# A change to a kernel

A Trainium2 kernel in raw Bass. Each change is traced through the code before it is run; then its result is given, and at the end why.

## The inputs

From the reference program:

~~~python
D_MODEL = 1024
BATCH = 1
SEQ = 256
DEPTH = 2
CHUNK = 64
RET_HEADS = 4
RET_QK_DIM = D_MODEL // RET_HEADS
RET_V_WIDTH = 2 * D_MODEL
RET_V_DIM = RET_V_WIDTH // RET_HEADS
CONV_WIDTH = D_MODEL
CONV_KERNEL = 31
N_BRANCHES = 2
IN_COLS = 2 * D_MODEL + 2 * RET_V_WIDTH + 2 * CONV_WIDTH + N_BRANCHES * D_MODEL
SPLITS = (
    D_MODEL,
    2 * D_MODEL,
    2 * D_MODEL + RET_V_WIDTH,
    2 * D_MODEL + 2 * RET_V_WIDTH,
    2 * D_MODEL + 2 * RET_V_WIDTH + CONV_WIDTH,
    2 * D_MODEL + 2 * RET_V_WIDTH + 2 * CONV_WIDTH,
)
D_FF = 2816
N_EXPERTS = 8
TOP_K = 2
EXPERT_D_FF = 1408
N_DENSE = (DEPTH + 1) // 2
N_MOE = DEPTH // 2
ROPE_BASE = 10000.0
EPS = 1e-6
kernel_name = "hybrid_retention_conformer_moe_trunk"
_drawn_inputs = setup_inputs
def setup_inputs(seed: int = 0) -> dict:
    key = jax.random.key(seed)
    ks = jax.random.split(key, 24)
    f32 = jnp.float32
    D = D_MODEL
    def nrm(k, shape, fan_in):
        return jax.random.normal(k, shape, f32) * (fan_in ** -0.5)
    def gain(k, shape):
        return 1.0 + 0.01 * jax.random.normal(k, shape, f32)
    def small(k, shape):
        return 0.01 * jax.random.normal(k, shape, f32)
    return {
        "x": jax.random.normal(ks[0], (BATCH, SEQ, D), f32),
        "mix_norm": gain(ks[1], (DEPTH, D)),
        "w_in": nrm(ks[2], (DEPTH, D, IN_COLS), D),
        "b_gate": small(ks[3], (DEPTH, N_BRANCHES * D)),
        "conv_w": nrm(ks[4], (DEPTH, CONV_KERNEL, CONV_WIDTH), CONV_KERNEL),
        "conv_b": small(ks[5], (DEPTH, CONV_WIDTH)),
        "conv_ln_g": gain(ks[6], (DEPTH, CONV_WIDTH)),
        "conv_ln_b": small(ks[7], (DEPTH, CONV_WIDTH)),
        "w_ret_o": nrm(ks[8], (DEPTH, RET_V_WIDTH, D), RET_V_WIDTH),
        "w_conv_o": nrm(ks[9], (DEPTH, CONV_WIDTH, D), CONV_WIDTH),
        "b_conv_o": small(ks[10], (DEPTH, D)),
        "w_out": nrm(ks[11], (DEPTH, D, D), D),
        "ffn_norm": gain(ks[12], (DEPTH, D)),
        "dense_w1": nrm(ks[13], (N_DENSE, D, D_FF), D),
        "dense_w3": nrm(ks[14], (N_DENSE, D, D_FF), D),
        "dense_w2": nrm(ks[15], (N_DENSE, D_FF, D), D_FF),
        "moe_router": nrm(ks[16], (N_MOE, D, N_EXPERTS), D),
        "moe_w1": nrm(ks[17], (N_MOE, N_EXPERTS, D, EXPERT_D_FF), D),
        "moe_w3": nrm(ks[18], (N_MOE, N_EXPERTS, D, EXPERT_D_FF), D),
        "moe_w2": nrm(ks[19], (N_MOE, N_EXPERTS, EXPERT_D_FF, D), EXPERT_D_FF),
        "final_norm": gain(ks[20], (D,)),
    }
def setup_inputs(seed=0):
    import zlib
    import numpy as np
    out = dict(_drawn_inputs(seed))
    spreads = {}
    factors = {'mix_norm': 2.778,
     'b_gate': 8.0,
     'conv_b': 3.845,
     'conv_ln_g': 16.241,
     'conv_ln_b': 16.316,
     'final_norm': 34.851,
     'b_conv_o': 6.692,
     'ffn_norm': 6.305}
    for name, (base, spread) in spreads.items():
        noise = np.random.default_rng([zlib.crc32(name.encode()), seed]).standard_normal(out[name].shape)
        drawn = base * np.exp(spread * noise) if base else spread * noise
        out[name] = __import__('jax').numpy.asarray(drawn.astype(out[name].dtype))
    for name, factor in factors.items():
        out[name] = (out[name] * factor).astype(out[name].dtype)
    return out
~~~

## The kernel

This version passes the check below. Parts that the changes do not touch are left out, as marked.

~~~python
from contextlib import ExitStack
import numpy as np
import concourse.bass as bass
from concourse import mybir
P = 128
D = 1024
T = 256
DEPTH = 2
KC = D // P
TT = T // P
HEADS = 4
QKD = D // HEADS
VW = 2 * D
VD = VW // HEADS
VC = VW // P
CHUNK = 64
TAPS = 31
PAD = TAPS - 1
DFF = 2816
NEXP = 8
EFF = 1408
EPS = 1e-6
UNIT = 8 * P
RING = 4
MG_TAPS = (5, 3, 4, 4, 4, 4, 3, 4, 3, 1, 1, 1, 1, 1, 1, 1)
RO_TAPS = (1, 2, 2, 3)
LN_MEAN, LN_CENTER, LN_VAR = 3, 5, 9
N_GLU, N_QK, N_V, N_G, N_MG, N_RO, N_CO, N_WO = 16, 16, 16, 16, 16, 16, 8, 8
GLU0 = 0
QK0 = GLU0 + N_GLU
V0 = QK0 + N_QK
G0 = V0 + N_V
MG0 = G0 + N_G
RO0 = MG0 + N_MG
TAIL0 = RO0 + N_RO
TAIL = [("co", 0), ("co", 1), ("co", 2)] + [u for c in range(N_CO - 3) for u in (("wo", c), ("co", c + 3))] + \
    [("wo", 5), ("wo", 6), ("wo", 7)]
MIXER_UNITS = TAIL0 + N_CO + N_WO
DENSE_CHUNKS = DFF // P
LAYER0 = (0, MIXER_UNITS + 3 * DENSE_CHUNKS)
UNITS = LAYER0[1] + MIXER_UNITS
STAGE_END = (MIXER_UNITS, LAYER0[1], UNITS)
ITEMS_MOST = NEXP + (2 * T) // (P + 1)
GROUPS = (3, 3, 3, 2)
assert sum(GROUPS) * P == EFF
BLOCKS = (("w1", 0), ("w3", 0), ("w1", 1), ("w3", 1), ("w2", 0), ("w1", 2), ("w3", 2), ("w2", 1),
          ("w1", 3), ("w3", 3), ("w2", 2), ("w2", 3))
NB = len(BLOCKS)
TURN_AFTER = (2, 4, 7, 10)
BIG = max(GROUPS) * D
LAST = min(GROUPS) * D
BIG_OF = {b: i for i, b in enumerate(b for b in BLOCKS if b[1] < 3)}
LAST_OF = {b: i for i, b in enumerate(b for b in BLOCKS if b[1] == 3)}
CHOSE_AT = 12
BRAW, BSPLIT = 4, 3
F32 = mybir.dt.float32
F32R = mybir.dt.float32r
U32 = mybir.dt.uint32
ALU = mybir.AluOpType
ACT = mybir.ActivationFunctionType
SCW = T + P
C_IDENT = 0
C_VEC = C_IDENT + P
VECS = ("mix", "convb", "lng", "lnb", "bga", "bgb", "bco", "ffn")
C_FIN = C_VEC + DEPTH * len(VECS) * KC
C_SM = C_FIN + KC
C_LATER = C_SM + 3 + NEXP
C_ONES = C_LATER
C_CW = C_ONES + P
C_ROUT = C_CW + DEPTH * KC * TAPS
C_TRI = C_ROUT + KC * NEXP
C_IOTA = C_TRI + P
C_COS = C_IOTA + P
C_SIN = C_COS + 2 * T
C_DEC = C_SIN + 2 * T
C_END = C_DEC + HEADS * SCW
def build(nc, xt, wts, big, last_group, consts, out):
    with ExitStack() as ctx:
        def sem(name):
            return ctx.enter_context(nc.semaphore(name))
        base = [nc.sbuf_base + (-nc.sbuf_base) % 64]
        places = {}
        def sb(name, shape, dt=F32, over=None, skip=0):
            size = 4 * int(np.prod(shape[1:]))
            if over is None:
                at = base[0]
                base[0] += size + (-size) % 64
                places[name] = (at, size)
            else:
                at, room = places[over]
                at += skip
                assert skip + size <= room, name
            return nc.alloc_sbuf_tensor_at(name, shape, dt, offset=at)
        x = sb("x", [P, KC, T])
        hnh = sb("hnh", [P, KC, T], F32R)
        hnl = sb("hnl", [P, KC, T], F32R)
        raw = sb("raw", [P, RING, UNIT])
        whi = sb("whi", [P, RING, UNIT], F32R)
        wlo = sb("wlo", [P, RING, UNIT], F32R)
        prob = sb("prob", [P, HEADS, SCW])
        rsq = sb("rsq", [P, 2, 4, T])
        q = sb("q", [P, HEADS, 2 * T])
        k = sb("k", [P, HEADS, 2 * T])
        v = sb("v", [P, HEADS, TT, VD])
        rh = sb("rh", [P, VC, T], F32R)
        g = sb("g", [P, VC, T])
        mga = sb("mga", [P, KC, T])
        mgb = sb("mgb", [P, KC, T])
        up = sb("up", [P, KC, PAD + T])
        cv = sb("cv", [P, KC, T])
        con = sb("con", [P, C_END])
        mtmp = sb("mtmp", [P, 2, T])
        itl_room = sb("itl_room", [P, 2, 3, P])
        small = sb("small", [P, 256])
        uh = sb("uh", [P, KC, T], F32R, over="q")
        ul = sb("ul", [P, KC, T], F32R, over="k")
        rl = sb("rl", [P, VC, T], F32R, over="v")
# ... lines 118 to 134 left out
        def across(first, size):
            places[first + "+"] = (places[first][0], size)
            return first + "+"
# ... lines 138 to 156 left out
        pa = [ctx.enter_context(nc.psum_tensor(f"pa{i}", [P, 512], F32)) for i in range(4)]
        pb = [ctx.enter_context(nc.psum_tensor(f"pb{i}", [P, 512], F32)) for i in range(4)]
# ... lines 159 to 163 left out
        before = con[:, C_TRI:C_TRI + P]
# ... lines 165 to 169 left out
        def vec(l, what, c):
            at = C_VEC + (l * len(VECS) + VECS.index(what)) * KC + c
            return con[:, at:at + 1]
        def tap(l, c, t):
            at = C_CW + (l * KC + c) * TAPS + t
            return con[:, at:at + 1]
# ... lines 176 to 178 left out
        hi_done, lo_done, unit_done = sem("hi_done"), sem("lo_done"), sem("unit_done")
# ... lines 180 to 198 left out
        lact, uh_done, ul_done = sem("lact"), sem("uh_done"), sem("ul_done")
        gated_done, mstep, mh_done, ml_done = sem("gated_done"), sem("mstep"), sem("mh_done"), sem("ml_done")
        fs_done, f32_done, fh_done, fl_done = sem("fs_done"), sem("f32_done"), sem("fh_done"), sem("fl_done")
        blanded = [sem(f"blanded{i}") for i in range(BRAW)]
# ... lines 203 to 210 left out
        FF = DENSE_CHUNKS
        H1, H3, Y = pa[0], pa[1], pa[2:4]
        SCAT = (pb[0], pb[1], pb[2], Y[0])
        UP_AT = [BLOCKS.index(("w1", i)) for i in range(4)]
        def block_source(e, j):
            b = BLOCKS[j]
            if b[1] < 3:
                return big[e, BIG_OF[b]], BIG
            return last_group[e, LAST_OF[b]], LAST
        def cols(j):
            return GROUPS[BLOCKS[j][1]] * D
        def n_items(eng):
            eng.wait_ge(plan_done, 1)
            return eng.value_load(plan[0:1, 0:1], min_val=NEXP, max_val=ITEMS_MOST)
# ... lines 225 to 229 left out
            def load(u, slot):
                sp.dma_start(raw[:, slot, :], wts[u]).then_inc(landed[slot], 16)
# ... lines 232 to 243 left out
            def load_item(i, e):
                for j in range(NB):
                    sp.wait_ge(lo_done, i * NB + (UNITS + j - BRAW + 1))
                    src, w = block_source(e, j)
                    sp.dma_start(braw[:, j % BRAW, 0:w], src).then_inc(blanded[j % BRAW], 16)
# ... lines 249 to 263 left out
        def _(pool):
            nc.gpsimd.memset(up[:, :, 0:PAD], 0.0).then_inc(pad_zero, 1)
            pool.wait_ge(lact, KC)
            nc.gpsimd.memset(up[:, :, 0:PAD], 0.0).then_inc(pad_zero, 1)
        @block.scalar
        def _(act):
            def split_hi(u):
                if isinstance(u, int) and u >= UNITS:
                    return
                act.wait_ge(landed[u % RING], 16 * (u // RING + 1))
                if u >= RING:
                    act.wait_ge(unit_done, u - RING + 1)
                nc.scalar.copy(whi[:, u % RING, :], raw[:, u % RING, :]).then_inc(hi_done, 1)
            def norm(n):
                if n:
                    nc.scalar.activation(small[:, 0:1], eps, ACT.Sqrt)
                for c in range(4):
                    if n == 0:
                        act.wait_ge(x_in[c], 16)
                    else:
                        act.wait_ge(x_done, 4 * (n - 1) + c + 1)
                    nc.scalar.activation(xsq[:, 2 * c:2 * c + 2, :], x[:, 2 * c:2 * c + 2, :],
# ... lines 286 to 304 left out
            def mixer(l):
                U = LAYER0[l]
                def first_tap(c):
                    if l == 0 and c == 0:
                        act.wait_ge(con2_in, 16)
                    act.wait_ge(u_done, 8 * l + c + 1)
                    nc.scalar.activation(cv[:, c, :], up[:, c, 0:T], ACT.Identity, bias=vec(l, "convb", c),
                                         scale=tap(l, c, 0)).then_inc(tap0, 1)
# ... lines 313 to 332 left out
                def squares(h):
                    act.wait_ge(pv_done, 4 * l + h + 1)
                    if 4 * l + h >= 2:
                        act.wait_ge(rstat_done, 4 * l + h - 1)
                    for b in range(2):
                        nc.scalar.activation(rsq[:, h % 2, 2 * b:2 * b + 2, :], pb[b][:, :],
                                             ACT.Square).then_inc(rsq_done, 1)
# ... lines 340 to 346 left out
                def ret_hi(h):
                    act.wait_ge(rn_done, 4 * l + h + 1)
                    nc.scalar.copy(rh[:, 4 * h:4 * h + 4, :], g[:, 4 * h:4 * h + 4, :]).then_inc(rh_done, 1)
# ... lines 350 to 363 left out
                for j in range(N_RO):
                    split_hi(U + RO0 + j + 4)
                    if j == LN_CENTER:
                        for c in range(4):
                            act.wait_ge(lcen, 8 * l + 2 * c + 2)
                            nc.scalar.activation(lnsq[:, 2 * c:2 * c + 2, :], cv[:, 2 * c:2 * c + 2, :],
                                                 ACT.Square).then_inc(lsq, 1)
                    if j == LN_VAR:
                        act.wait_ge(lstat, l + 1)
                        nc.scalar.activation(root[:, :], pb[3][:, 0:T], ACT.Sqrt, bias=eps).then_inc(lrms, 1)
                    if LN_VAR < j <= LN_VAR + 4:
                        c = j - LN_VAR - 1
                        for cc in (2 * c, 2 * c + 1):
                            act.wait_ge(lnrm, 8 * l + cc + 1)
# ... lines 378 to 387 left out
            def ffn():
                U, F = MIXER_UNITS, DENSE_CHUNKS
# ... lines 390 to 402 left out
            def split_block(i, j):
                act.wait_ge(blanded[j % BRAW], i * (16 * NB // BRAW) + 16 * (j // BRAW + 1))
                act.wait_ge(unit_done, i * NB + (UNITS + j - BSPLIT + 1))
                w = cols(j % NB)
                nc.scalar.copy(bhi[:, j % BSPLIT, 0:w], braw[:, j % BRAW, 0:w]).then_inc(hi_done, 1)
            def tokens():
                for b in range(4):
                    act.wait_ge(tok_tr, b + 1)
                    nc.scalar.copy(hth[:, b // 2, (b % 2) * 512:(b % 2) * 512 + 512], pa[b][:, :]).then_inc(tokh_done, 1)
            def rows(i):
                act.wait_ge(gath_done, i + 1)
                nc.scalar.copy(slot_gate, pb[2][:, 0:1])
                for b in range(2):
                    nc.scalar.copy(xgh[:, 4 * b:4 * b + 4, :], pb[b][:, :]).then_inc(xgh_done, 1)
            def outputs(i):
                act.wait_ge(unit_done, i * NB + UNITS)
                for b in range(2):
                    nc.scalar.copy(ysh[:, b * 512:(b + 1) * 512], Y[b][:, :]).then_inc(yh_done, 1)
# ... lines 421 to 443 left out
                            act.wait_ge(trh_done, i * 4 + (gr + 1))
                            nc.scalar.copy(ith[:, gr % 2, 0:w, :], pb[3][:, 0:w * P]).then_inc(fh_done, 1)
                        if j == NB - 1:
                            outputs(i + 1)
                        split_block(i, j + BSPLIT)
                        if j == 10:
                            rows(i + 1)
                        if j == 1:
                            act.wait_ge(str_done, i + 1)
                            nc.scalar.copy(selt[:, :], pb[3][:, 0:T]).then_inc(st_done, 1)
            norm(0)
            mixer(0)
            norm(1)
            ffn()
            norm(2)
            mixer(1)
            norm(3)
            moe()
            norm(4)
        @block.vector
        def _(dve):
            def split_lo(u):
                if u >= UNITS:
                    return
                dve.wait_ge(hi_done, u + 1)
                if u >= RING:
                    dve.wait_ge(unit_done, u - RING + 1)
                nc.vector.tensor_tensor(wlo[:, u % RING, :], raw[:, u % RING, :],
                                        whi[:, u % RING, :].bitcast(F32), ALU.subtract).then_inc(lo_done, 1)
            def conv_ops(l, first, last):
                taps = TAPS - 1
                for n in range(first, min(last, KC * taps)):
                    c, t = 2 * (n // (2 * taps)) + n % 2, (n % (2 * taps)) // 2 + 1
                    if t == 1:
                        dve.wait_ge(tap0, KC * l + c + 1)
                    else:
                        dve.wait_ge(conv, l * KC * taps + n - 1)
                    nc.vector.scalar_tensor_tensor(out=cv[:, c, :], in0=up[:, c, t:t + T], scalar=tap(l, c, t),
                                                   in1=cv[:, c, :], op0=ALU.mult, op1=ALU.add).then_inc(conv, 1)
            def square_sum(n, c):
                dve.wait_ge(sq_done, 4 * n + c + 1)
                nc.vector.tensor_tensor(xsum[:, c, :], xsq[:, 2 * c, :], xsq[:, 2 * c + 1, :],
                                        ALU.add).then_inc(sum_done, 1)
            def add_outputs(k, units):
                for p in range(4):
                    if p >= 2:
                        square_sum(k + 1, p - 2)
                    if p < 3:
                        dve.wait_ge(acc_done, 3 * k + p + 1)
                    else:
                        dve.wait_ge(unit_done, units)
                    xx = x[:, 2 * p:2 * p + 2, :]
                    nc.vector.tensor_tensor(xx, pb[p][:, :].rearrange("p (c t) -> p c t", c=2), xx,
                                            ALU.add).then_inc(x_done, 1)
            def norm(n):
                for c in range(4):
                    if n == 0 or n == 4 or c >= 2:
                        square_sum(n, c)
                dve.wait_ge(rms_done, n + 1)
                nc.vector.reciprocal(small[:, 4:4 + TT], small[:, 2:2 + TT]).then_inc(inv_done, 1)
                if n <= len(STAGE_END):
                    split_lo(STAGE_END[n - 1] + 3 if n else 0)
                dve.wait_ge(bc_done, n + 1)
                last = n == 2 * DEPTH
                for c in range(KC):
                    gain = con[:, C_FIN + c:C_FIN + c + 1] if last else vec(n // 2, ("mix", "ffn")[n % 2], c)
                    nc.vector.scalar_tensor_tensor(out=(yout if last else hn32)[:, c, :], in0=x[:, c, :], scalar=gain,
                                                   in1=pa[3][:, 0:T], op0=ALU.mult, op1=ALU.mult).then_inc(
                                                       fin_done if last and c % 2 else n32_done, 1)
                if n >= 2 * DEPTH - 1:
                    return
                for c in range(4):
                    dve.wait_ge(nh_done, 8 * n + 2 * c + 2)
                    nc.vector.tensor_tensor(hnl[:, 2 * c:2 * c + 2, :], hn32[:, 2 * c:2 * c + 2, :],
                                            hnh[:, 2 * c:2 * c + 2, :].bitcast(F32), ALU.subtract).then_inc(nl_done, 1)
                if n == 0:
                    for u in range(1, 4):
                        split_lo(u)
            def mixer(l):
                U = LAYER0[l]
                for p in range(8):
                    if l == 0 and p == 2:
                        dve.wait_ge(con2_in, 16)
                    split_lo(U + GLU0 + 2 * p + 4)
                    dve.wait_ge(sig_done, 8 * l + p + 1)
                    if p == 0:
                        dve.wait_ge(pad_zero, l + 1)
                    nc.vector.tensor_tensor(up[:, p, PAD:], pa[p % 4][:, 0:T], sig[:, p % 2, :],
                                            ALU.mult).then_inc(u_done, 1)
                    split_lo(U + GLU0 + 2 * p + 5)
                    conv_ops(l, 6 * max(0, p - 2), 6 * max(0, p - 1))
                done = 36
                for p in range(8):
                    dst, h = (q, p) if p < 4 else (k, p - 4)
                    split_lo(U + QK0 + 2 * p + 4)
                    dve.wait_ge(unit_done, U + QK0 + 2 * p + 2)
                    if p >= 2 or l:
                        dve.wait_ge(qk_done, 2 * (8 * l + p - 1))
                    nc.vector.tensor_tensor(rot[:, p % 2, 0, :], pa[p % 4][:, :], cos2, ALU.mult).then_inc(rot_step, 1)
                    nc.vector.tensor_tensor(rot[:, p % 2, 1, :], pa[p % 4][:, :], sin2, ALU.mult).then_inc(rot_step, 1)
                    conv_ops(l, done, done + 2)
                    split_lo(U + QK0 + 2 * p + 5)
                    dve.wait_ge(rot_step, 2 * (8 * l + p + 1))
                    nc.vector.tensor_tensor(dst[:, h, 0:T], rot[:, p % 2, 0, 0:T], rot[:, p % 2, 1, T:],
                                            ALU.subtract).then_inc(qk_done, 1)
                    nc.vector.tensor_tensor(dst[:, h, T:], rot[:, p % 2, 1, 0:T], rot[:, p % 2, 0, T:],
                                            ALU.add).then_inc(qk_done, 1)
                    done += 2
                for j in range(N_V):
                    split_lo(U + V0 + j + 4)
                    conv_ops(l, done, done + 4 - (j % 4 == 3))
                    done += 4 - (j % 4 == 3)
                conv_ops(l, done, done + 8)
                done += 8
                for h in range(HEADS):
                    dve.wait_ge(score_done, 4 * l + h + 1)
                    nc.vector.tensor_tensor(prob[:, h, :], pb[h][:, 0:SCW], con[:, C_DEC + h * SCW:C_DEC + (h + 1) * SCW],
                                            ALU.mult).then_inc(prob_done, 1)
                def gate_r(h):
                    dve.wait_ge(pv_done, 4 * l + h + 1)
                    dve.wait_ge(g_done, 8 * l + 2 * h + 2)
                    for b in range(2):
                        c = 4 * h + 2 * b
                        dve.wait_ge(rsq_done, 8 * l + 2 * h + b + 1)
                        nc.vector.tensor_tensor(g[:, c:c + 2, :], pb[b][:, :].rearrange("p (c t) -> p c t", c=2),
                                                g[:, c:c + 2, :], ALU.mult).then_inc(rg_done, 1)
                    nc.vector.tensor_tensor(rsq[:, h % 2, 0:2, :], rsq[:, h % 2, 0:2, :], rsq[:, h % 2, 2:4, :],
                                            ALU.add).then_inc(rsum_done, 1)
                for p in range(8):
                    split_lo(U + G0 + 2 * p + 4)
                    conv_ops(l, done, done + 5)
                    done += 5
                    split_lo(U + G0 + 2 * p + 5)
                    conv_ops(l, done, done + 4)
                    done += 4
                    if p in (2, 4, 6):
                        gate_r((p - 2) // 2)
                def ret_norm(h):
                    dve.wait_ge(rbc_done, 4 * l + h + 1)
                    bc = pb[h // 2][:, (h % 2) * T:(h % 2) * T + T]
                    nc.vector.tensor_tensor(g[:, 4 * h:4 * h + 4, :], g[:, 4 * h:4 * h + 4, :],
                                            bc.rearrange("p (o t) -> p o t", o=1).broadcast_to([P, 4, T]),
                                            ALU.mult).then_inc(rn_done, 1)
                def ret_lo(h):
                    dve.wait_ge(rh_done, 4 * l + h + 1)
                    nc.vector.tensor_tensor(rl[:, 4 * h:4 * h + 4, :], g[:, 4 * h:4 * h + 4, :],
                                            rh[:, 4 * h:4 * h + 4, :].bitcast(F32), ALU.subtract).then_inc(rl_done, 1)
                for j in range(N_MG):
                    split_lo(U + MG0 + j + 4)
                    if j == 1:
                        gate_r(3)
                    if j == 6:
                        dve.wait_ge(rrms_done, l + 1)
                        nc.vector.reciprocal(small[:, 16:24], small[:, 8:16]).then_inc(rinv_done, 1)
                    if j in (9, 10, 12, 14):
                        ret_norm((9, 10, 12, 14).index(j))
                    if j in (11, 13, 15):
                        ret_lo((j - 11) // 2)
                    conv_ops(l, done, done + MG_TAPS[j])
                    done += MG_TAPS[j]
                def halves(src, done):
                    nc.vector.tensor_tensor(lsum[:, :, :], src[:, 0:4, :], src[:, 4:8, :], ALU.add).then_inc(done, 1)
                    dve.wait_ge(done, 2 * l + 1)
                    nc.vector.tensor_tensor(lsum[:, 0:2, :], lsum[:, 0:2, :], lsum[:, 2:4, :], ALU.add).then_inc(done, 1)
                for j in range(N_RO):
                    c = 2 * (j // 4) + j % 2
                    if j % 4 >= 2:
                        dve.wait_ge(unit_done, U + RO0 + j + 1)
                        if j == 2:
                            dve.wait_ge(mg_done, 8 * l + 8)
                        nc.vector.tensor_tensor(gated[:, c, :], pa[c % 4][:, 0:T],
                                                mga[:, c, :], ALU.mult).then_inc(gated_done, 1)
                    split_lo(U + RO0 + j + 4)
                    if j == 0:
                        ret_lo(3)
                    if j <= LN_MEAN:
                        last = KC * (TAPS - 1) if j == LN_MEAN else done + RO_TAPS[j]
                        conv_ops(l, done, last)
                        done = last
                    if j == LN_MEAN:
                        dve.wait_ge(conv, (l + 1) * KC * (TAPS - 1))
                        halves(cv, lsum1)
                    if j == LN_CENTER:
                        dve.wait_ge(lmean, l + 1)
                        for c in range(KC):
                            nc.vector.tensor_tensor(cv[:, c, :], cv[:, c, :], pb[2][:, 0:T], ALU.subtract).then_inc(lcen, 1)
                    if j == LN_CENTER + 1:
                        dve.wait_ge(lsq, 4 * l + 4)
                        halves(lnsq, lsum2)
                    if j == LN_VAR:
                        dve.wait_ge(lrms, l + 1)
                        nc.vector.reciprocal(inv[:, :], root[:, :]).then_inc(linv, 1)
                        dve.wait_ge(linv, l + 1)
                        for c in range(KC):
                            nc.vector.tensor_tensor(cv[:, c, :], cv[:, c, :], inv[:, :], ALU.mult).then_inc(lnrm, 1)
                    if LN_VAR + 1 < j <= LN_VAR + 5:
                        c = j - LN_VAR - 2
                        dve.wait_ge(uh_done, 4 * l + c + 1)
                        nc.vector.tensor_tensor(ul[:, 2 * c:2 * c + 2, :], cv[:, 2 * c:2 * c + 2, :],
                                                uh[:, 2 * c:2 * c + 2, :].bitcast(F32), ALU.subtract).then_inc(ul_done, 1)
                for n, (what, c) in enumerate(TAIL):
                    if what == "co":
                        m = 3 * (8 * l + c)
                        dve.wait_ge(unit_done, U + TAIL0 + n + 1)
                        nc.vector.scalar_tensor_tensor(out=mtmp[:, c % 2, :], in0=pa[c % 4][:, 0:T],
                                                       scalar=vec(l, "bco", c), in1=mgb[:, c, :], op0=ALU.add,
                                                       op1=ALU.mult).then_inc(mstep, 1)
                        dve.wait_ge(ul_done, 4 * l + 4)
                        dve.wait_ge(mstep, m + 1)
                        nc.vector.tensor_tensor(cv[:, c, :], mtmp[:, c % 2, :], gated[:, c, :], ALU.add).then_inc(mstep, 2)
                    if n < len(TAIL) - 1:
                        split_lo(U + TAIL0 + n + 4)
                    if what == "co":
                        dve.wait_ge(mh_done, 8 * l + c + 1)
                        nc.vector.tensor_tensor(ml[:, c, :], cv[:, c, :], mh[:, c, :].bitcast(F32),
                                                ALU.subtract).then_inc(ml_done, 1)
                add_outputs(2 * l, U + MIXER_UNITS)
            def ffn():
                U, F = MIXER_UNITS, DENSE_CHUNKS
                for f in range(F):
                    split_lo(U + 3 * f + 3 + (f == 0))
                    dve.wait_ge(fs_done, f + 1)
                    nc.vector.tensor_tensor(f32_[:, f % 2, :], fs[:, f % 2, :], pa[f % 4][:, T:2 * T],
                                            ALU.mult).then_inc(f32_done, 1)
                    if f:
# ... lines 669 to 674 left out
            def split_block(i, j):
                dve.wait_ge(hi_done, i * NB + (UNITS + j + 1))
                w = cols(j % NB)
                nc.vector.tensor_tensor(blo[:, j % BSPLIT, 0:w], braw[:, j % BRAW, 0:w],
                                        bhi[:, j % BSPLIT, 0:w].bitcast(F32), ALU.subtract).then_inc(lo_done, 1)
            def tokens():
                for b in range(4):
                    dve.wait_ge(tokh_done, b + 1)
                    at = slice((b % 2) * 512, (b % 2) * 512 + 512)
                    nc.vector.tensor_tensor(htl[:, b // 2, at], pa[b][:, :], hth[:, b // 2, at].bitcast(F32),
                                            ALU.subtract).then_inc(tokl_done, 1)
            def route():
                lg, mx, ix = small[:, 48:64], small[:, 84:100], small[:, 100:116].bitcast(U32)
                step = [0]
                def then(ins, wait=False):
                    ins.then_inc(top, 1)
                    step[0] += 1
                    if wait:
                        dve.wait_ge(top, step[0])
# ... lines 694 to 696 left out
                for t in range(TT):
                    then(nc.vector.max(mx[:, 8 * t:8 * t + 8], lg[:, 8 * t:8 * t + 8]), t == TT - 1)
                m = mx.rearrange("p (t e) -> p t e", t=TT)
                then(nc.vector.tensor_tensor(small[:, 76:78].rearrange("p (t o) -> p t o", o=1), m[:, :, 1:2],
# ... lines 701 to 743 left out
                pick(0)
                then(nc.vector.tensor_tensor_scan(rank, over, over, 0.0, ALU.add, ALU.max), True)
                pf = small[:, 240:244]
                then(nc.vector.tensor_scalar(pf[:, 0:1], rank[:, 7:8], float(NEXP), None, ALU.add))
# ... lines 748 to 761 left out
            def pick(i):
                for t in range(TT):
                    where = slot_of[:, i, t:t + 1] if isinstance(i, int) else \
                        slot_of[:, bass.ds(i, 1), t:t + 1].rearrange("p i t -> p (i t)")
                    nc.vector.tensor_scalar(sel[:, t, :], slot_no, where, None, ALU.is_equal).then_inc(chosen, 1)
            def rows(i):
                for b in range(2):
                    dve.wait_ge(xgh_done, i * 2 + (b + 1))
                    nc.vector.tensor_tensor(xgl[:, 4 * b:4 * b + 4, :], pb[b][:, :].rearrange("p (c s) -> p c s", c=4),
                                            xgh[:, 4 * b:4 * b + 4, :].bitcast(F32), ALU.subtract).then_inc(xgl_done, 1)
            def outputs(i):
                for b in range(2):
                    dve.wait_ge(yh_done, i * 2 + (b + 1))
                    at = slice(b * 512, (b + 1) * 512)
                    nc.vector.tensor_tensor(ysl[:, at], Y[b][:, :], ysh[:, at].bitcast(F32),
                                            ALU.subtract).then_inc(yl_done, 1)
            def accumulate(i, done):
                for p in range(4):
                    dve.wait_ge(scat_done, i * 4 + (p + 1))
                    xx = x[:, 2 * p:2 * p + 2, :]
                    nc.vector.tensor_tensor(xx, SCAT[p][:, :].rearrange("p (c t) -> p c t", c=2), xx,
                                            ALU.add).then_inc(done, 1)
            def moe():
                split_block(0, 0)
# ... lines 786 to 831 left out
        def _(pe):
            mm = nc.tensor.matmul
            def tiles(u, dst, xh, xl, first, last):
                s = u % RING
                pe.wait_ge(hi_done, u + 1)
                for i in range(8):
                    w = whi[:, s, i * P:(i + 1) * P]
                    mm(dst(i), w, xh(i), start=first(i), stop=False, skip_group_check=True)
                    mm(dst(i), w, xl(i), start=False, stop=False, skip_group_check=True)
                pe.wait_ge(lo_done, u + 1)
                for i in range(8):
                    ins = mm(dst(i), wlo[:, s, i * P:(i + 1) * P], xh(i), start=False, stop=last(i),
                             skip_group_check=True)
                ins.then_inc(unit_done, 1)
# ... lines 846 to 862 left out
            def into_all(u, ah, al, first, last):
                def dst(i):
                    return pb[i // 2][:, (i % 2) * T:(i % 2) * T + T]
# ... lines 866 to 872 left out
                for p in range(4):
                    for i in (2 * p, 2 * p + 1):
# ... lines 875 to 877 left out
                        ins = mm(dst(i), wlo[:, s, at], ah, start=False, stop=True, skip_group_check=True)
                    ins.then_inc(acc_done if p < 3 else unit_done, 1)
            def project(u, dst, ah, al, k0=0, first=True, last=True):
                tiles(u, lambda i: dst, lambda i: ah[:, k0 + i, :], lambda i: al[:, k0 + i, :],
                      first=lambda i: first and i == 0, last=lambda i: last and i == 7)
            def mean(dst, done):
                for c in range(2):
                    ins = mm(dst, mean_of, lsum[:, c, :], start=c == 0, stop=c == 1)
                ins.then_inc(done, 1)
            def spread(dst, per_token, done):
                for t in range(TT):
                    ins = mm(dst[:, t * P:(t + 1) * P], per_token[:, t:t + 1].broadcast_to([P, P]), ident,
                             start=True, stop=True)
                ins.then_inc(done, 1)
            def norm(n):
                if n == 0:
                    pe.wait_ge(con_in, 16)
                for c in range(4):
                    pe.wait_ge(sum_done, 4 * n + c + 1)
                    for t in range(TT):
                        ins = mm(pa[0][:, t:t + 1], xsum[:, c, t * P:(t + 1) * P], inv_d, start=c == 0 and t == 0,
                                 stop=c == 3, skip_group_check=True)
                ins.then_inc(stat_done, 1)
                pe.wait_ge(inv_done, n + 1)
                spread(pa[3][:, 0:T], small[:, 4:4 + TT], bc_done)
            def mixer(l):
                U = LAYER0[l]
                def half(j):
                    return pa[(j // 2) % 4][:, (j % 2) * T:(j % 2) * T + T]
                opening(U + GLU0, 2 * l, half)
                for j in range(4, N_GLU):
                    project(U + GLU0 + j, half(j), hnh, hnl)
                for j in range(N_QK):
                    project(U + QK0 + j, half(j), hnh, hnl)
                for cg in range(4):
                    for j in range(4):
                        u = U + V0 + 4 * cg + j
                        s = u % RING
                        pe.wait_ge(hi_done, u + 1)
                        for part in range(2):
                            if part:
                                pe.wait_ge(lo_done, u + 1)
                            for kk in range(2):
                                w = (wlo if part else whi)[:, s, kk * 512:(kk + 1) * 512]
                                for t in range(TT):
                                    dst = pa[(2 * cg + t) % 4][:, :]
                                    for a in ((hnh,) if part else (hnh, hnl)):
                                        ins = mm(dst, a[:, 2 * j + kk, t * P:(t + 1) * P], w,
                                                 start=j == 0 and kk == 0 and part == 0 and a is hnh,
                                                 stop=j == 3 and part == 1 and kk == 1, skip_group_check=True)
                        ins.then_inc(unit_done, 1)
                pe.wait_ge(qk_done, 16 * l + 16)
                for h in range(HEADS):
                    for t in range(TT):
                        n0, dst = t * P, pb[h][:, 0:T] if t == 0 else pb[h][:, T:SCW]
                        for c in range(2):
                            ins = mm(dst, k[:, h, c * T + t * P:c * T + (t + 1) * P], q[:, h, c * T + n0:(c + 1) * T],
                                     start=c == 0, stop=c == 1)
                    ins.then_inc(score_done, 1)
                def pv(h):
                    pe.wait_ge(prob_done, 4 * l + 4)
                    pe.wait_ge(v_done, 2 * (4 * l + h + 1))
                    if h:
                        pe.wait_ge(rg_done, 8 * l + 2 * h)
                        pe.wait_ge(rsq_done, 8 * l + 2 * h)
                    for e in range(4):
                        dst = pb[e // 2]
                        o = (e % 2) * T
                        mm(dst[:, o:o + T], v[:, h, 0, e * P:(e + 1) * P], prob[:, h, 0:T], start=True, stop=True)
                        ins = mm(dst[:, o + P:o + T], v[:, h, 1, e * P:(e + 1) * P], prob[:, h, T:SCW], start=False,
                                 stop=True, skip_group_check=True)
                    ins.then_inc(pv_done, 1)
                def rstat(h):
                    pe.wait_ge(rsum_done, 4 * l + h + 1)
                    for t in range(TT):
                        for c in range(2):
                            ins = mm(pb[2][:, 8 + 2 * h + t:9 + 2 * h + t], rsq[:, h % 2, c, t * P:(t + 1) * P], inv_v,
                                     start=c == 0, stop=c == 1)
                    ins.then_inc(rstat_done, 1)
                for p in range(8):
                    project(U + G0 + 2 * p, half(2 * p), hnh, hnl)
                    project(U + G0 + 2 * p + 1, half(2 * p + 1), hnh, hnl)
                    if p % 2:
                        pv(p // 2)
                    if p in (4, 6):
                        rstat((p - 4) // 2)
                for p in range(8):
                    project(U + MG0 + 2 * p, half(2 * p), hnh, hnl)
                    if p == 4:
                        pe.wait_ge(rg_done, 8 * l + 8)
                        pe.wait_ge(rsq_done, 8 * l + 8)
                        pe.wait_ge(rinv_done, l + 1)
                        for h in range(HEADS):
                            spread(pb[h // 2][:, (h % 2) * T:(h % 2) * T + T], small[:, 16 + 2 * h:18 + 2 * h], rbc_done)
                    project(U + MG0 + 2 * p + 1, half(2 * p + 1), hnh, hnl)
                    if p < 2:
                        rstat(2 + p)
                for j in range(N_RO):
                    c, part = 2 * (j // 4) + j % 2, (j % 4) // 2
                    if j in (0, 2):
                        pe.wait_ge(rh_done, 4 * l + 2 + j)
                        pe.wait_ge(rl_done, 4 * l + 2 + j)
                    project(U + RO0 + j, pa[c % 4][:, 0:T], rh, rl, k0=8 * part, first=part == 0, last=part == 1)
                    if j == LN_MEAN + 1:
                        pe.wait_ge(lsum1, 2 * l + 2)
                        mean(pb[2][:, 0:T], lmean)
                    if j == LN_VAR:
                        pe.wait_ge(lsum2, 2 * l + 2)
                        mean(pb[3][:, 0:T], lstat)
                pe.wait_ge(uh_done, 4 * l + 4)
                pe.wait_ge(ul_done, 4 * l + 4)
                for n, (what, c) in enumerate(TAIL):
                    u = U + TAIL0 + n
                    if what == "co":
                        if c >= 4:
                            pe.wait_ge(mstep, 3 * (8 * l + c - 4) + 1)
                        project(u, pa[c % 4][:, 0:T], uh, ul)
                    else:
                        pe.wait_ge(mh_done, 8 * l + c + 1)
                        pe.wait_ge(ml_done, 8 * l + c + 1)
                        into_all(u, mh[:, c, :], ml[:, c, :], first=c == 0, last=c == N_WO - 1)
            def ffn():
                U, F = MIXER_UNITS, DENSE_CHUNKS
                def down(f, u):
                    pe.wait_ge(fh_done, f + 1)
                    pe.wait_ge(fl_done, f + 1)
                    into_all(u, fhh[:, f % 4, :], fhl[:, f % 4, :], first=f == 0, last=f == F - 1)
                opening(U, 1, lambda j: pa[j // 2][:, (j % 2) * T:(j % 2) * T + T])
                for f in range(F + 1):
                    if 1 < f < F:
                        u = U + 3 * f - 1
                        project(u, pa[f % 4][:, 0:T], hnh, hnl)
                        project(u + 1, pa[f % 4][:, T:2 * T], hnh, hnl)
                    if f:
                        down(f - 1, U + 3 * f + 1 - (f == F) * 2)
            def route():
                for t in range(TT):
                    for c in range(KC):
                        if t == 0:
                            pe.wait_ge(n32_done, 8 * 3 + c + 1)
                        ins = mm(pb[2][:, 48 + 8 * t:56 + 8 * t], hn32[:, c, t * P:(t + 1) * P],
                                 con[:, C_ROUT + c * NEXP:C_ROUT + (c + 1) * NEXP], start=c == 0, stop=c == KC - 1)
                ins.then_inc(logit_done, 1)
                pe.wait_ge(x_done, 12)
                for b in range(4):
                    for i in range(4):
                        c = 4 * (b % 2) + i
                        ins = nc.tensor.transpose(pa[b][:, i * P:(i + 1) * P], hn32[:, c, (b // 2) * P:(b // 2 + 1) * P], ident)
                    ins.then_inc(tok_tr, 1)
                pe.wait_ge(top, CHOSE_AT)
                chose = small[:, 216:232]
                at = [pb[2][:, 64 + 8 * i:72 + 8 * i] for i in range(3)]
                mm(at[0], before, chose[:, 0:8], start=True, stop=True)
                mm(at[1], ones, chose[:, 0:8], start=True, stop=False)
                mm(at[1], before, chose[:, 8:16], start=False, stop=True)
                mm(at[2], ones, chose[:, 0:8], start=True, stop=False)
                mm(at[2], ones, chose[:, 8:16], start=False, stop=True).then_inc(pos_done, 1)
            def gather(i):
                for c in range(KC):
                    dst = pb[c // 4][:, (c % 4) * P:(c % 4 + 1) * P]
                    for t in range(TT):
                        mm(dst, hth[:, t, c * P:(c + 1) * P], sel[:, t, :], start=t == 0, stop=False)
                        mm(dst, htl[:, t, c * P:(c + 1) * P], sel[:, t, :], start=False, stop=t == TT - 1)
                for t in range(TT):
                    gate = gate_of[:, i, t:t + 1] if isinstance(i, int) else \
                        gate_of[:, bass.ds(i, 1), t:t + 1].rearrange("p i t -> p (i t)")
                    ins = mm(pb[2][:, 0:1], sel[:, t, :].bitcast(F32), gate, start=t == 0, stop=t == TT - 1)
                ins.then_inc(gath_done, 1)
            def scatter(i):
                pe.wait_ge(yh_done, i * 2 + 2)
                pe.wait_ge(yl_done, i * 2 + 2)
                pe.wait_ge(st_done, i + 1)
                for p in range(4):
                    for c in (2 * p, 2 * p + 1):
                        dst = SCAT[p][:, (c % 2) * T:(c % 2) * T + T]
                        mm(dst, ysh[:, c * P:(c + 1) * P], selt[:, :], start=True, stop=False)
                        ins = mm(dst, ysl[:, c * P:(c + 1) * P], selt[:, :], start=False, stop=True)
                    ins.then_inc(scat_done, 1)
            def block_up(i, j):
                s, w = j % BSPLIT, GROUPS[BLOCKS[j][1]] * P
                dst = (H1 if BLOCKS[j][0] == "w1" else H3)[:, 0:w]
                pe.wait_ge(hi_done, i * NB + (UNITS + j + 1))
                for c in range(KC):
                    mm(dst, xgh[:, c, :], bhi[:, s, c * w:(c + 1) * w], start=c == 0, stop=False)
                    mm(dst, xgl[:, c, :], bhi[:, s, c * w:(c + 1) * w], start=False, stop=False)
                pe.wait_ge(lo_done, i * NB + (UNITS + j + 1))
                for c in range(KC):
                    ins = mm(dst, xgh[:, c, :], blo[:, s, c * w:(c + 1) * w], start=False, stop=c == KC - 1)
                ins.then_inc(unit_done, 1)
            def block_down(i, j):
                s, gr = j % BSPLIT, BLOCKS[j][1]
                pe.wait_ge(fh_done, i * 4 + (FF + gr + 1))
                pe.wait_ge(fl_done, i * 4 + (FF + gr + 1))
                if gr == 0:
                    pe.wait_ge(x_acc, i * 4 + 4)
                pe.wait_ge(hi_done, i * NB + (UNITS + j + 1))
                for part in range(2):
                    if part:
                        pe.wait_ge(lo_done, i * NB + (UNITS + j + 1))
                    for c in range(GROUPS[gr]):
                        for b in range(2):
                            w = (blo if part else bhi)[:, s, c * D + b * 512:c * D + (b + 1) * 512]
                            for a in ((ith,) if part else (ith, itl)):
                                ins = mm(Y[b][:, :], a[:, gr % 2, c, :], w, start=gr == 0 and c == 0 and a is ith and not part,
                                         stop=gr == 3 and part == 1 and c == GROUPS[gr] - 1, skip_group_check=True)
                ins.then_inc(unit_done, 1)
            def turn(i, gr):
                pe.wait_ge(f32_done, i * 4 + (FF + gr + 1))
                pe.wait_ge(fl_done, i * 4 + (FF + gr))
                if gr == 0:
                    pe.wait_ge(st_done, i + 2)
                for c in range(GROUPS[gr]):
                    ins = nc.tensor.transpose(pb[3][:, c * P:(c + 1) * P], inner[:, c * P:(c + 1) * P], ident)
                ins.then_inc(trh_done, 1)
            def moe():
# ... lines 1093 to 1098 left out
                with pe.Fori(0, n, 1) as i:
                    for j in range(NB):
# ... lines 1101 to 1111 left out
                        if BLOCKS[j][0] == "w3":
                            if j > 1:
                                pe.wait_ge(f32_done, i * 4 + (FF + BLOCKS[j][1]))
                        (block_down if BLOCKS[j][0] == "w2" else block_up)(i, j)
                        if j == 1:
                            scatter(i)
# ... lines 1118 to 1132 left out
def columns(w):
    kk, n = w.shape
    w = w.reshape(kk // D, KC, P, n // P, P)
    return w.transpose(3, 0, 2, 1, 4).reshape(-1, P, UNIT)
def wide(w):
    w = w.reshape(4, 2, P, w.shape[1] // 512, 512)
    return w.transpose(3, 0, 2, 1, 4).reshape(-1, P, UNIT)
def kernel(**inputs):
# ... lines 1141 to 1143 left out
    def pairs(u, w):
        return np.stack([u, w], 1).reshape(-1, P, UNIT)
    wts = np.empty((UNITS, P, UNIT), np.float32)
    for l in range(DEPTH):
        U = LAYER0[l]
# ... lines 1149 to 1168 left out
    for b in BLOCKS:
        n0, w = sum(GROUPS[:b[1]]) * P, GROUPS[b[1]] * P
        m = a["moe_" + b[0]][0]
        if b[0] == "w2":
            m = m[:, n0:n0 + w].reshape(NEXP, w // P, P, D)
        else:
            m = m[:, :, n0:n0 + w].reshape(NEXP, KC, P, w)
        m = m.transpose(0, 2, 1, 3).reshape(NEXP, P, -1)
        if b[1] < 3:
            big[:, BIG_OF[b]] = m
        else:
            last_group[:, LAST_OF[b]] = m
    con = np.zeros((P, C_END), np.float32)
# ... lines 1182 to 1184 left out
    con[:, C_COS:C_COS + 2 * T] = np.tile(np.cos(ang), 2)
    con[:, C_SIN:C_SIN + 2 * T] = np.tile(np.sin(ang), 2)
# ... lines 1187 to 1214 left out
    args = [nc.dram_tensor(n, v.shape, F32, kind="ExternalInput").ap() for n, v in feeds.items()]
    args.append(nc.dram_tensor("out", (P, KC, T), F32, kind="ExternalOutput").ap())
# ... lines 1217 to 1220 left out
~~~

## The check

Each version is built for the chip and then run in the instruction-level simulator with its race detector on. The run must end, and the outputs must be finite and agree with the reference within bounds. A version can fail by a data race, a semaphore race, a deadlock, NaN or inf, wrong values, a read of memory that it has not written, or a refusal by the build. The simulator fills memory that was never written with NaN and refuses most reads of bytes that still belong to an earlier tile.

## Change 1, to the kernel above

~~~diff
--- before.py
+++ after.py
@@ -24,7 +24,7 @@
 RING = 4
 MG_TAPS = (5, 3, 4, 4, 4, 4, 3, 4, 3, 1, 1, 1, 1, 1, 1, 1)
 RO_TAPS = (1, 2, 2, 3)
-LN_MEAN, LN_CENTER, LN_VAR = 3, 5, 9
+LN_MEAN, LN_CENTER, LN_VAR = 3, 5, 8
 N_GLU, N_QK, N_V, N_G, N_MG, N_RO, N_CO, N_WO = 16, 16, 16, 16, 16, 16, 8, 8
 GLU0 = 0
 QK0 = GLU0 + N_GLU
~~~

### Trace

1. The only hunk changes `LN_VAR` from 9 to 8; `LN_MEAN` = 3 and `LN_CENTER` = 5 stay. It moves three places in the RO loop of `mixer(l)`. On PE, `mean(pb[3][:, 0:T], lstat)` moves to j = 8. On scalar, `root` moves to j = 8 and the `uh` work to j = 9..12. On vector, `inv` and the `cv` scaling move to j = 8, and the `ul` work to j = 10..13. Semaphores: `lsum2`, `lstat`, `lrms`, `linv`, `lnrm`, `lact`, `uh_done`, `ul_done`. Bank: `pb[3]`. No shape changes.

2. Do the index windows still hold four trips inside `range(16)`? Scalar: `LN_VAR < j <= LN_VAR + 4` gives j = 9, 10, 11, 12, so c = `j - LN_VAR - 1` = 0..3. Vector: `LN_VAR + 1 < j <= LN_VAR + 5` gives j = 10..13, c = 0..3. All four chunk pairs are covered, and the totals 4l+4 awaited before TAIL on `uh_done` and `ul_done` are still produced.

3. Is the variance sum ready for PE at j = 8? PE finishes unit RO0+8, then runs `pe.wait_ge(lsum2, 2 * l + 2)`. The producer is `halves(lnsq, lsum2)` at vector j = 6, after `dve.wait_ge(lsq, 4 * l + 4)`. Scalar makes `lsq` at j = 5 after `lcen`, which vector makes at j = 5 after `lmean`, which PE makes after unit 4. Every producer index is below 8, and the `lsum2` wait names the complete count, 2 for l = 0 and 4 for l = 1.

4. Could PE stall at unit 8 itself? It needs `hi_done` and `lo_done` for RO0+8, made by scalar and vector at j = 4 through the `+ 4` offset. The `split_hi` there needs `unit_done` through unit 4, already behind PE. No cycle arises.

5. Scalar at j = 8: `split_hi(U+RO0+12)` comes first and needs unit 8 finished; PE signals that before its `mean`. Then `act.wait_ge(lstat, l + 1)` is met by the mean. Vector at j = 8: `split_lo` of unit 12 needs the scalar copy issued before scalar's `lstat` wait; then `lrms` comes from scalar. Since 8 % 4 is 0, no gated multiply stands in front. At the old 9 the shape was the same.

6. Scalar j = 9: `split_hi` of unit 13 needs unit 9, whose lo split is vector j = 5. Then `lnrm` 8l+1 and 8l+2 come from vector j = 8. Vector j = 10: the gated multiply waits for unit 10, whose splits lie at j = 6; `split_lo` of unit 14 needs scalar j = 10, and `uh_done` 4l+1 is from scalar j = 9. Scalar j = 10 needs `lnrm` from vector j = 8 and unit 10. Last trip: vector j = 13 waits for `uh_done` 4l+4 from scalar j = 12, whose hi split needs unit 12; that unit's lo split is vector j = 8. Closed for both layers.

7. Is `pb[3]` free one unit sooner? Its earlier reader is the vector score multiply for h = 3, and `pv` waits for `prob_done` 4l+4, long before RO on PE. `ret_norm` reads only `pb[0]` and `pb[1]`. RO projections write `pa`, and the other mean uses `pb[2]`. The next PE write to `pb[3]` is `into_all` at TAIL, behind `uh_done` and `ul_done` 4l+4, which follow the `root` read. No bank meeting.

8. Same-engine read after write on vector: `cv` centred at j = 5 is read at j = 8. The chain `lcen` → `lsq` → `lsum2` → `lstat` → `lrms` orders it. `inv` is read after `dve.wait_ge(linv, l + 1)`. The Trainium skill's VectorE page says such a read needs a semaphore, since the DRAIN does not make it safe; these waits supply it.

9. Overlays: `uh` is over `q` and `ul` over `k`, whose matmul reads end before `score_done`; that precedes G, MG and RO. `lsum` is rewritten at j = 6 after `lmean`, unchanged. The placement of `root`, `inv`, `lnsq` and `gated` is left out, as are scalar lines 378-387; unit 8's printed PE reads touch only `rh`, `rl` and the weight rings. Nothing printed has its last use between units 8 and 9.

10. Numerics: the same operations act on the same values, one trip earlier. The riskiest new access is scalar reading `pb[3]` at j = 8, closed by `act.wait_ge(lstat, l + 1)` against the mean's increment. No fault is found on printed lines; the residual doubt is the unseen overlay of `root` and `inv`. The forecast is a pass.

Verdict before the run: it passes the check (chance of passing: 93 in 100).

### Result

The version failed with a data race.

~~~text
PsumBankConflict: PSUM bank conflict (core 0): PE WRITE(pa2) and the earlier DVE READ(pa2) both use PSUM bank 2, partitions 0-31, and nothing orders them: the earlier instruction is DVE instruction #452 and engine PE is only synchronized with DVE instructions through #451.
Prior Instruction I-3020 : DVE TensorTensor wait:S[unit_done]>=95 out=[dt.float32@gated_75_set+1536:[[2048, 128], [1, 256]]] in=[dt.float32@pa2_set:[[512, 128], [1, 256]], dt.float32@mga_62_set+1536:[[2048, 128], [1, 256]]] op=AluOpType.mult  update:S[gated_done]++1
Current Instruction I-7337 :  PE Matmult wait:S[hi_done]>=99 out=[dt.float32@pa2_set:[[512, 128], [1, 256]]] in=[dt.float32r@uh_70_set:[[2048, 128], [1, 256]], dt.float32r@whi_53_set+2048:[[4096, 128], [1, 128]]] start_tensor_calc=True stop_tensor_calc=False tile_size=(128, 128) tile_position=(0, 0) 
~~~

## Trying a fix

The message sets PE's write of `pa2` in tail unit 98 (`hi_done` >= 99, `co` 2) against DVE #452, the `gated` multiply at j = 14 (`unit_done` >= 95, offset 1536, so c = 6, bank `pa[2]`). Before TAIL, PE awaits `uh_done` and `ul_done` 4l+4. With `LN_VAR` 9 the last `ul` subtract stood at j = 14, behind that multiply; with 8 it stands at j = 13, before it, so PE knows DVE only through #451. `lo_done` for unit 98 comes after the multiply, but PE awaits it after the hi matmuls. A repair must order `gated` c = 6 before `co` 2: that is `gated_done` 8l+7. `co` 0 and 1 follow j = 10 and 11 through `ul_done`; `co` 3 follows j = 15 through `ml_done` at `wo` 0; `co` 4 to 7 await `mstep`.

~~~diff
--- before.py
+++ after.py
@@ -992,4 +992,6 @@
                         if c >= 4:
                             pe.wait_ge(mstep, 3 * (8 * l + c - 4) + 1)
+                        if c == 2:
+                            pe.wait_ge(gated_done, 8 * l + 7)
                         project(u, pa[c % 4][:, 0:T], uh, ul)
                     else:
~~~

The seventh `gated_done` increment of each layer belongs to the c = 6 multiply, so PE cannot overwrite `pa[2]` before that read ends. The multiply needs only unit 94, already finished by PE, so no cycle arises. The eighth increment follows the counted seven on the same engine, which keeps the count safe. Left-out overlays in the tail or in layer 1 could still hide another fault, but layer 0 ran through the moved work cleanly up to this write. Chance of passing: 92 in 100.

The patched version passed the check.

The run confirms that waiting for the seventh `gated_done` increment orders the tail write after the multiply, and that no further fault of the check lay behind this one. It does not show how a chip behaves, as the patched version was not run on one. The patch cures the fault with a real order for that one unit, keeps `LN_VAR` at 8, and gives up only PE starting `co` 2 ahead of that read. The printed lines show no other place to mend.

## Why change 1 failed

The Trainium skill's PSUM page gives the rule: two engines on one bank and quadrant need an order. Before the change, a wait for `ul` work supplied it by position alone; no wait named the `gated` read. On a chip such a collision raises an error and corrupts reads, and an early matmul would replace unread data. A chip is exposed, although two whole `co` units precede the write, so a hit may be rare (not run).

The trace in hindsight. Step 2 counted only totals: "the totals 4l+4 awaited before TAIL on `uh_done` and `ul_done` are still produced". It did not ask which other vector work the last `ul_done` increment used to follow. Step 6 ended its last trip at j = 13, so the gated multiply at j = 14 was never set against the moved increment. Step 7 looked for bank meetings in `pb[3]` alone and passed over `pa` with "RO projections write `pa`"; its "No bank meeting" is false for `pa2`.

The printed code showed it: `dst` for `co` is `pa[c % 4]`, the gated read is `pa[c % 4]`, PE waits on `mstep` only for c >= 4, and in the failing version no PE wait on `gated_done` is printed. Step 10 is wrong too: the riskiest access was not scalar's read of `pb[3]` but PE's write of `pa2`, and the fault lay on printed lines, not in an unseen overlay. The patched version keeps the move and adds the missing wait. The count checks in steps 3 to 5 hold.

To carry over. When a constant moves an increment to an earlier trip on its engine, list the accesses that the increment used to follow and now precedes. For each consumer that waits on that count, check that some other order covers those accesses before it makes a conflicting access to the same bytes or, in PSUM, any access from another engine to the same bank and quadrant.
